# A change to a kernel

A Trainium2 kernel in Tile for eight cores. Each change is traced through the code before it is run; then its result is given, and at the end why.

## The inputs

From the reference program:

~~~python
D_MODEL = 1024
BATCH = 1
SEQ = 1024
DEPTH = 1
CHUNK = 64
N_META = 16
BLOCK = math.gcd(N_META, CHUNK)
N_MIXERS = 2
N_LAYERS_A = (DEPTH + N_MIXERS - 1) // N_MIXERS
N_LAYERS_B = DEPTH // N_MIXERS
EPS = 1e-6
D_FF = 2816
A_HEADS = 8
A_DK = D_MODEL // 2 // A_HEADS
A_DV = D_MODEL // A_HEADS
A_CONV = 4
A_QK = A_HEADS * A_DK
A_V = A_HEADS * A_DV
A_COLS = 2 * A_QK + 2 * A_V + 2 * A_HEADS
B_HEADS = 8
B_DK = 128
B_DV = D_MODEL // B_HEADS
B_F = B_HEADS * B_DK
B_I = B_HEADS * B_DV
B_COLS = 2 * B_F + 2 * B_I
kernel_name = 'hybrid_mlstm_hgrn2_macaron_trunk'
_drawn_inputs = setup_float32
def setup_float32(seed: int = 0) -> dict:
    key = jax.random.key(0)
    ks = jax.random.split(key, 16)
    f32 = jnp.float32
    x = jax.random.normal(ks[0], (BATCH, SEQ, D_MODEL), f32)
    meta_tokens = jax.random.normal(ks[1], (N_META, D_MODEL), f32)
    norm_gains = 1.0 + 0.1 * jax.random.normal(ks[2], (DEPTH, 6, D_MODEL), f32)
    ffn_w_in = jax.random.normal(ks[3], (DEPTH, 2, D_MODEL, 2 * D_FF), f32) * D_MODEL ** -0.5
    ffn_w_out = jax.random.normal(ks[4], (DEPTH, 2, D_FF, D_MODEL), f32) * D_FF ** -0.5
    a_w_in = jax.random.normal(ks[5], (N_LAYERS_A, D_MODEL, A_COLS), f32) * D_MODEL ** -0.5
    a_conv_w = jax.random.normal(ks[6], (N_LAYERS_A, A_CONV, 2 * A_QK), f32) * A_CONV ** -0.5
    a_conv_b = 0.01 * jax.random.normal(ks[7], (N_LAYERS_A, 2 * A_QK), f32)
    i_bias = 0.1 * jax.random.normal(ks[8], (N_LAYERS_A, A_HEADS), f32)
    f_bias_a = jnp.linspace(3.0, 6.0, A_HEADS, dtype=f32)[None, :] + 0.1 * jax.random.normal(ks[9], (N_LAYERS_A, A_HEADS), f32)
    a_gate_b = jnp.concatenate([i_bias, f_bias_a], axis=-1)
    a_w_out = jax.random.normal(ks[10], (N_LAYERS_A, A_V, D_MODEL), f32) * A_V ** -0.5
    b_w_in = jax.random.normal(ks[11], (N_LAYERS_B, D_MODEL, B_COLS), f32) * D_MODEL ** -0.5
    b_f_bias = 0.1 * jax.random.normal(ks[12], (N_LAYERS_B, B_F), f32)
    b_lb_raw = 0.5 * jax.random.normal(ks[13], (DEPTH, B_F), f32)
    b_g_norm = 1.0 + 0.1 * jax.random.normal(ks[14], (N_LAYERS_B, B_I), f32)
    b_w_out = jax.random.normal(ks[15], (N_LAYERS_B, B_I, D_MODEL), f32) * B_I ** -0.5
    return {'x': x, 'meta_tokens': meta_tokens, 'norm_gains': norm_gains, 'ffn_w_in': ffn_w_in,
            'ffn_w_out': ffn_w_out, 'a_w_in': a_w_in, 'a_conv_w': a_conv_w, 'a_conv_b': a_conv_b,
            'a_gate_b': a_gate_b, 'a_w_out': a_w_out, 'b_w_in': b_w_in, 'b_f_bias': b_f_bias,
            'b_lb_raw': b_lb_raw, 'b_g_norm': b_g_norm, 'b_w_out': b_w_out}
def setup_float32(seed=0):
    import zlib
    import numpy as np
    out = dict(_drawn_inputs(seed))
    spreads = {}
    factors = {'a_conv_b': 3.946}
    for name, (base, spread) in spreads.items():
        noise = np.random.default_rng([zlib.crc32(name.encode()), seed]).standard_normal(out[name].shape)
        drawn = base * np.exp(spread * noise) if base else spread * noise
        out[name] = __import__('jax').numpy.asarray(drawn.astype(out[name].dtype))
    for name, factor in factors.items():
        out[name] = (out[name] * factor).astype(out[name].dtype)
    return out
def setup_inputs():
    return {k: jnp.asarray(v).astype(jnp.bfloat16) for k, v in setup_float32(0).items()}
~~~

## The kernel

This version passes the check below. Parts that the changes do not touch are left out, as marked.

~~~python
import contextlib
import math
from concourse import mybir
import concourse.bass as bass
from concourse.libnrt import ArmIdentity
from concourse.replica_groups import get_dma_mask_from_physical
BF = mybir.dt.bfloat16
F32 = mybir.dt.float32
AF = mybir.ActivationFunctionType
ALU = mybir.AluOpType
ET = mybir.EngineType
GROUPS = [list(range(8))]
D = 1024
EPS = 1e-6
KSCALE = 8.0
NEG = -1.0e30
def core_at(arm, logical):
    return next(a.pa for a in (ArmIdentity(k, n=512) for k in range(512))
                if a.logical == logical and a.node_id_4 == arm.node_id_4)
def target(arm):
    return core_at(arm, arm.logical - arm.logical % 8)
def input_shard_spec():
    return {}
def bc(ap, axis, n):
    v = ap.unsqueeze(axis)
    shape = list(v.shape)
    shape[axis] = n
    return v.to_broadcast(shape)
def kernel(tc, ins, outs):
    nc = tc.nc
# ... lines 31 to 33 left out
    MT = [128, 128, 96]
    stack = contextlib.ExitStack()
    with stack:
        wp = stack.enter_context(tc.sbuf_pool(name="wp", bufs=1))
        cp = stack.enter_context(tc.sbuf_pool(name="cp", bufs=1))
        actp = stack.enter_context(tc.sbuf_pool(name="actp", bufs=1))
        work = stack.enter_context(tc.sbuf_pool(name="work", bufs=2))
        pp = stack.enter_context(tc.psum_pool(name="pp", bufs=8))
        def bank(name):
            return pp.tile([128, 512], F32, name=name, tag="bank")
        pid = nc.sync.partition_id()
        manual = contextlib.ExitStack()
        manual.enter_context(tc.manual_schedule(engines={ET.PE, ET.Activation, ET.DVE, ET.Pool}))
        ident = cp.tile([128, 128], BF, name="ident")
        identf = cp.tile([128, 128], F32, name="identf")
        ones_d = cp.tile([128, 128], BF, name="ones_d")
        ones_2d = cp.tile([128, 128], BF, name="ones_2d")
        onesf = cp.tile([128, 128], F32, name="onesf")
        eps = cp.tile([128, 1], F32, name="eps")
        mhalf = cp.tile([128, 1], F32, name="mhalf")
        tiny = cp.tile([128, 1], F32, name="tiny")
        logk = cp.tile([128, 1], F32, name="logk")
        nc.scalar.preload_act_table_set("silu_and_others")
        nc.vector.memset(ones_d[:], 1.0 / D)
        nc.vector.memset(identf[:], 1.0)
        nc.gpsimd.affine_select(identf[:], identf[:], [[-1, 128]], ALU.is_equal, 0.0, base=0, channel_multiplier=1)
        nc.vector.memset(eps[:], EPS)
        nc.vector.memset(mhalf[:], -0.5)
# ... lines 62 to 66 left out
        NR = [8, 8, 6]
        recv = [actp.tile([128, NR[m], 130], BF, name=f"recv{m}") for m in range(3)]
        zr = actp.tile([8, 2, 130], F32, name="zr")
        zq = actp.tile([128, 8, 130], BF, name="zq")
        vr = actp.tile([128, 8, 130], BF, name="vr")
        yr = actp.tile([128, 8, 128], BF, name="yr")
        GN = 98
        sstack = stack.enter_context(contextlib.ExitStack())
        sp_ = sstack.enter_context(tc.sbuf_pool(name="startup", bufs=1))
        ug = sp_.tile([128, 8, GN], BF, name="ug")
        gat = [sp_.tile([128, 8, 4 * GN], BF, name=f"gat{i}") for i in range(2)]
        stack_cc = stack.enter_context(contextlib.ExitStack())
        cc = stack_cc.enter_context(tc.collective(
            replica_groups=GROUPS, shared_outs=[b[:] for b in (*recv, zr, zq, vr, yr, *gat)], sems=9))
        def exchange(i, dst, src, pattern="R p S f -> S p R f", repeat=None):
            how = {"repeat": repeat} if repeat else {"rearrange": pattern}
            inc = cc.remote_dma_broadcast_einops(dst, src, remote_sem=cc.sems[i], **how)
            cc.wait_inc(cc.sems[i], inc, acquire=[dst])
        def warm(n):
            w = bank("warm")
            for _ in range(n):
                nc.tensor.matmul(w[:, 0:128], lhsT=ones_d[:], rhs=ones_d[:], start=True, stop=True, skip_group_check=True)
        warm(20)
        win0 = sp_.tile([128, 8, 2, 352], BF, name="win0")
        def xtile(name, n=128):
            return sp_.tile([128, 1024], BF, name=name, tag="xt", bufs=5)
        xt = [xtile("x0"), xtile("x1")]
        BN = [256, 4 * GN, 4 * GN]
        u1T = sp_.tile([128, 8, 256], BF, name="u1T")
        xg = xtile("xg")
        xo = xtile("xo")
        xom = xtile("xom")
        graw = sp_.tile([48, 128], BF, name="graw")
        for t in range(2):
            nc.sync.dma_start(out=xt[t][:], in_=x[128 * t:128 * t + 128, :])
        nc.scalar.dma_start(out=graw[:], in_=ins["norm_gains"][0].rearrange("i (k p) -> (i k) p", p=128))
        nc.sync.dma_start(out=xg[0:96], in_=x.rearrange("(o r) d -> o r d", r=128)[2:8, bass.ds(pid * 16, 16)])
        nc.sync.dma_start(out=xg[96:98], in_=meta[bass.ds(pid * 2, 2), :])
        wsrc = ins["ffn_w_in"][0, 0].rearrange("(k p) (h f) -> p k h f", p=128, h=2)
        for k in range(4):
            for h in range(2):
                nc.sync.dma_start(out=win0[:, 2 * k:2 * k + 2, h],
                                  in_=wsrc[:, 2 * k:2 * k + 2, h, bass.ds(pid * 352, 352)])
        nc.sync.dma_start(out=xo[:], in_=x[bass.ds(pid * 128, 128), :])
        cw = cp.tile([5, 128], BF, name="cw")
        gb = cp.tile([8, 2], BF, name="gb")
        small = [(xom[0:2], meta[bass.ds(pid * 2, 2), :])]
        for g in range(2):
            small.append((gb[:, g:g + 1], ins["a_gate_b"][0, bass.ds(pid + 8 * g, 1)].partition_broadcast(8)))
        for half in range(2):
            sl = bass.ds(pid * 64 + 512 * half, 64)
            small.append((cw[0:4, 64 * half:64 * half + 64], ins["a_conv_w"][0, :, sl]))
            small.append((cw[4:5, 64 * half:64 * half + 64], ins["a_conv_b"][0:1, sl]))
        wgr = cp.tile([128, 8, 16], BF, name="wgr")
        aw = ins["a_w_in"][0].rearrange("(k p) f -> p k f", p=128)
        nc.sync.dma_start(out=wgr[:], in_=aw[:, :, 3072:3088])
        NW = 18
        last, gate = [], []
        def wload(dst, src):
            i = nc.sync.dma_start(out=dst, in_=src)
            last.append(i)
            if gate:
                tc.add_manual_dep(
                    i.ins, gate.pop().ins.name,
                    mybir.DependencyInfo(mybir.DependencyClass.Sync, mybir.DependencyReason.DATA), reason="gate")
            depth = 4 if 40 < len(last) < 73 else 5
            if len(last) > depth:
                tc.add_manual_dep(
                    i.ins, last[-1 - depth].ins.name,
                    mybir.DependencyInfo(mybir.DependencyClass.Sync, mybir.DependencyReason.DATA), reason="depth")
        def unit(name):
            return wp.tile([128, 2048], BF, name=name, tag="W", bufs=NW)
        wout1 = [[None] * 4 for _ in range(3)]
        src1 = ins["ffn_w_out"][0, 0].rearrange("(r f) d -> f r d", r=8)
        src1b = ins["ffn_w_out"][0, 0].rearrange("(r f) d -> r f d", r=8)
        for m in range(3):
            for q in range(NR[m] // 2):
                w = unit(f"wo1_{m}_{q}")[:].rearrange("p (r d) -> p r d", r=2)
                wout1[m][q] = w
                for r in range(2):
                    if m < 2:
                        wload(w[:, r], src1[128 * m:128 * m + 128, 2 * q + r])
                    else:
                        f0 = 256 + 16 * (2 * q + r)
                        wload(w[:, r], src1b[:, f0:f0 + 16])
                    if small:
                        nc.sync.dma_start(out=small[0][0], in_=small[0][1])
                        small.pop(0)
        ain = []
        for c in range(12):
            w = unit(f"ain{c}")[:].rearrange("p (k f) -> p k f", k=8)
            ain.append(w)
            for hf in range(2):
                wload(w[:, 4 * hf:4 * hf + 4], aw[:, 4 * hf:4 * hf + 4, 256 * c:256 * c + 256])
        dq = bass.ds(pid % 4 * 256, 256)
        g5 = cp.tile([128, 256], BF, name="g5")
        nc.sync.dma_start(out=g5[:], in_=ins["norm_gains"][0, 5, dq].partition_broadcast(128))
        aout = []
        aov = ins["a_w_out"][0].rearrange("(k p) d -> p k d", p=128)
        for q in range(4):
            w = unit(f"aout{q}")[:].rearrange("p (k d) -> p k d", k=2)
            aout.append(w)
            for j in range(2):
                wload(w[:, j], aov[:, 2 * q + j])
        win2, wout2 = {}, []
        src2 = ins["ffn_w_in"][0, 1].rearrange("(k p) (h f) -> p k h f", p=128, h=2)
        src3 = ins["ffn_w_out"][0, 1].rearrange("(f p) d -> p f d", p=128)
        def load_win2(p, qs=range(2)):
            for q in qs:
                w = unit(f"wi2_{p}_{q}")[:].rearrange("p (k h f) -> p k h f", k=4, h=2)
                win2.setdefault(p, []).append(w)
                for h in range(2):
                    wload(w[:, :, h], src2[:, 4 * q:4 * q + 4, h, 256 * p:256 * p + 256])
        def load_wout2(q):
            n = min(8, 22 - 8 * q)
            w = unit(f"wo2_{q}")[:].rearrange("p (f d) -> p f d", f=8)
            wout2.append(w)
            wload(w[:, 0:n], src3[:, 8 * q:8 * q + n, dq])
# ... lines 185 to 191 left out
        gT = cp.tile([128, 6, 8], F32, name="gT")
        g1h = cp.tile([128, 8], F32, name="g1h")
# ... lines 194 to 196 left out
        def gains():
            nc.vector.tensor_copy(gT[:].rearrange("p a b -> p (a b)"), gpsb[:, 0:48])
            nc.vector.tensor_scalar(g1h[:], gT[:, 1], 0.5, None, ALU.mult)
            nc.vector.tensor_scalar(gT[:, 0], gT[:, 0], math.sqrt(D), None, ALU.mult)
        def norm_a(src, n, split=0):
            ss = work.tile([128, 2], F32, name="ss", bufs=9)
            rs = work.tile([128, 1], F32, name="rs", bufs=9)
            if split:
                sq = work.tile([128, 1024], BF, name="sq", bufs=1)
                nc.scalar.activation(sq[:n, 0:split], src[:, 0:split], AF.Square, accum_out=ss[:n, 0:1])
            if split < 1024:
                sqd = work.tile([128, 1024], BF, name="sqd", tag="xs", bufs=3)
                nc.vector.scalar_tensor_tensor(sqd[:n, split:1024], src[:, split:1024], 1.0, src[:, split:1024],
                                               ALU.mult, ALU.mult, accum_out=ss[:n, 1:2])
            if 0 < split < 1024:
                nc.gpsimd.tensor_scalar(rs[:n], ss[:n, 0:1], ss[:n, 1:2], D * EPS, ALU.add, ALU.add)
            else:
                c = 1 if split == 0 else 0
                nc.gpsimd.tensor_scalar(rs[:n], ss[:n, c:c + 1], D * EPS, None, ALU.add)
            nc.gpsimd.tensor_tensor(rs[:n], rs[:n], mhalf[:n], ALU.pow)
            return rs
        xs, tps = {}, {}
        def scale(t, src, n):
            xs[t] = work.tile([128, 1024], BF, name="xs", tag="xs", bufs=3)
            nc.vector.tensor_scalar(xs[t][:n], src, rs[t][:n], None, ALU.mult)
        def trans(t, n):
            tp = bank("tp")
            tps[t] = tp[:].bitcast(BF).rearrange("p (k t) -> p k t", k=8)
            for k in range(8):
                nc.tensor.transpose(tps[t][:, k, 0:n], xs[t][:n, 128 * k:128 * k + 128], ident[:n, :n])
        def evac(t, k0=0, k1=8):
            nc.vector.tensor_copy(u1T[:, k0:k1, 128 * t:128 * t + 128], tps[t][:, k0:k1])
        def fold(k):
            nc.vector.tensor_scalar(win0[:, k], win0[:, k], gT[:, 0, k:k + 1], None, ALU.mult)
        acts = [actp.tile([128, 8, 130], BF, name=f"act{m}", tag=f"act{m}") for m in range(3)]
        def piece_mm(m, b, pg, pu, k):
            M = MT[m]
            rhs = u1T[:, k] if b == 0 else gat[k // 4][:, 4 * b - 4:4 * b, GN * (k % 4):GN * (k % 4) + GN]
            for h, ps in ((0, pg), (1, pu)):
                nc.tensor.matmul(ps[:M, 0:BN[b]], lhsT=win0[:, k, h, 128 * m:128 * m + M], rhs=rhs,
                                 start=(k == 0), stop=(k == 7))
        def piece_ev(m, b, pg, pu):
            M = MT[m]
            sg = work.tile([128, 512], BF, name="sg", bufs=3)
            nc.scalar.activation(sg[:M, 0:BN[b]], pg[:M, 0:BN[b]], AF.Silu)
            if b == 0:
                nc.vector.tensor_tensor(
                    acts[m][:M, 0:2, 0:128], sg[:M, 0:256].rearrange("p (s t) -> p s t", t=128),
                    pu[:M, 0:256].rearrange("p (s t) -> p s t", t=128), ALU.mult)
                return
            rr = slice(4 * b - 4, 4 * b)
            g, u = (v[:M, 0:4 * GN].rearrange("p (r c) -> p r c", c=GN) for v in (sg, pu))
            nc.vector.tensor_tensor(
# ... lines 250 to 255 left out
        def b0_mm(k):
            for m in range(3):
                piece_mm(m, 0, *b0[m], k)
        rs[0] = norm_a(xt[0][:], 128, 512)
        rs[1] = norm_a(xt[1][:], 128, 512)
        warm(16)
        scale(0, xt[0][:], 128)
        trans(0, 128)
        gains()
        scale(1, xt[1][:], 128)
        warm(8)
        trans(1, 128)
# ... lines 268 to 271 left out
        evac(1, 4, 8)
        scale("g", xg[0:GN], GN)
        trans("g", GN)
        for k in range(1, 3):
# ... lines 276 to 295 left out
        xoT = cp.tile([128, 8, 130], BF, name="xoT")
# ... lines 297 to 306 left out
        def prep_res(n):
            rg = work.tile([128, 8, 130], BF, name="rg", tag="rg", bufs=1)
            rsq = work.tile([128, 8, 130], BF, name="rsq", tag="rsq", bufs=1)
            return rg, rsq
        def res_sum(rsq, n):
            sp = bank("sa")
            for d in range(8):
                nc.tensor.matmul(sp[:, 0:n], lhsT=ones_d[:], rhs=rsq[:, d, 0:n], start=(d == 0), stop=(d == 7))
            A = work.tile([128, 130], F32, name="A", tag="A", bufs=2)
            return A, lambda: nc.vector.tensor_scalar(A[:, 0:n], sp[:, 0:n], EPS, None, ALU.add)
        YG = [(0, 2), (2, 4), (4, 6), (6, 7), (7, 8)]
        DY = [(j, d - a) for j, (a, b) in enumerate(YG) for d in range(a, b)]
        def post_norm(mm, ybanks, gy, gu, res, rg, A, n, name):
            ysq = work.tile([128, 8, 130], BF, name="ysq", bufs=1)
            yg = work.tile([128, 8, 130], BF, name="yg", bufs=1)
            yx = work.tile([128, 8, 130], BF, name="yx", bufs=1)
            ygq = work.tile([128, 8, 130], BF, name="ygq", bufs=1)
            ygg = work.tile([128, 8, 130], BF, name="ygg", bufs=1)
            sp = bank("sums")
            sq = bank("sumq")
            def sumq(j):
                for d in range(*YG[j]):
                    nc.tensor.matmul(sq[:, 0:n], lhsT=ones_d[:], rhs=ysq[:, d, 0:n],
                                     start=(d == 0), stop=(d == 7), skip_group_check=True)
            def sums(j):
                for i, (st, src) in enumerate(((ones_2d, yx), (ones_d, ygq))):
                    for d in range(*YG[j]):
                        nc.tensor.matmul(sp[:, n * i:n * i + n], lhsT=st[:], rhs=src[:, d, 0:n],
                                         start=(d == 0 and i == 0), stop=(d == 7), skip_group_check=True)
            t = work.tile([128, 8, 130], BF, name="tt", bufs=1)
            ln = work.tile([128, 130], F32, name="ln")
            w = work.tile([128, 130], BF, name="w")
            r = work.tile([128, 130], BF, name="r")
            tq = work.tile([128, 130], F32, name="tq")
            last = len(YG) - 1
            def sl(j):
                return slice(*YG[j])
            def first(j):
                d0, d1 = YG[j]
                v = ybanks[j][:, 0:(d1 - d0) * n].rearrange("p (d t) -> p d t", t=n)
                nc.scalar.activation(ysq[:, sl(j), 0:n], v, AF.Square)
                nc.vector.tensor_tensor(yg[:, sl(j), 0:n], v, bc(gy[:, sl(j)], 2, n), ALU.mult)
            def second(j):
                if j == last:
                    nc.vector.tensor_tensor(ygq[:, sl(j), 0:n], yg[:, sl(j), 0:n], yg[:, sl(j), 0:n], ALU.mult)
                else:
                    nc.scalar.activation(ygq[:, sl(j), 0:n], yg[:, sl(j), 0:n], AF.Square)
                nc.vector.tensor_tensor(yx[:, sl(j), 0:n], yg[:, sl(j), 0:n], res[:, sl(j)], ALU.mult)
                nc.gpsimd.tensor_tensor(ygg[:, sl(j), 0:n], yg[:, sl(j), 0:n], bc(gu[:, sl(j)], 2, n), ALU.mult)
            for j in range(last + 1):
                mm(j)
                first(j)
                if j:
                    second(j - 1)
                if j == 3:
                    sumq(0)
                    sums(0)
            for j in range(1, last + 1):
                sumq(j)
            nc.scalar.activation(ln[:, 0:n], sq[:, 0:n], AF.Ln, bias=eps[:])
            second(last)
            for j in range(1, last):
                sums(j)
            nc.scalar.activation(w[:, 0:n], ln[:, 0:n], AF.Exp, scale=0.5)
            sums(last)
            warm(8)
            nc.vector.scalar_tensor_tensor(tq[:, 0:n], sq[:, 0:n], EPS, A[:, 0:n], ALU.add, ALU.mult)
            def tmul(eng, d0, d1):
                eng.tensor_tensor(t[:, d0:d1, 0:n], rg[:, d0:d1, 0:n], bc(w[:, 0:n], 1, d1 - d0), ALU.mult)
            def tadd(eng, d0, d1):
                eng.tensor_tensor(t[:, d0:d1, 0:n], t[:, d0:d1, 0:n], ygg[:, d0:d1, 0:n], ALU.add)
            s2 = work.tile([128, 130], F32, name="s2")
            tmul(nc.gpsimd, 6, 8)
            tadd(nc.gpsimd, 6, 8)
            tmul(nc.vector, 0, 2)
            tmul(nc.vector, 2, 4)
            tadd(nc.vector, 0, 2)
            tadd(nc.vector, 2, 4)
            tmul(nc.vector, 4, 6)
            nc.vector.tensor_tensor(tq[:, 0:n], tq[:, 0:n], sp[:, n:2 * n], ALU.add)
            tadd(nc.vector, 4, 6)
            nc.vector.tensor_tensor(s2[:, 0:n], w[:, 0:n], sp[:, 0:n], ALU.mult)
            nc.vector.scalar_tensor_tensor(s2[:, 0:n], tq[:, 0:n], -1.0, s2[:, 0:n], ALU.mult, ALU.max)
            nc.vector.tensor_tensor(s2[:, 0:n], s2[:, 0:n], tq[:, 0:n], ALU.add)
            ln2 = work.tile([128, 130], F32, name="ln2")
            rho = cp.tile([128, n], BF, name="rho" + name)
            nc.scalar.activation(ln2[:, 0:n], s2[:, 0:n], AF.Ln, bias=tiny[:])
            nc.scalar.activation(rho[:], ln2[:, 0:n], AF.Exp, scale=-0.5)
            nc.scalar.activation(r[:, 0:n], ln[:, 0:n], AF.Exp, scale=-0.5)
            rr = work.tile([128, 130], F32, name="rr")
            nc.scalar.activation(rr[:, 0:n], ln[:, 0:n], AF.Exp, scale=-1.0)
            h = cp.tile([128, 8, n], BF, name="h" + name)
            def h_fn():
                nc.vector.tensor_tensor(h[:], yg[:, :, 0:n], bc(r[:, 0:n], 1, 8), ALU.mult)
                nc.vector.tensor_tensor(h[:], h[:], res, ALU.add)
                A = work.tile([128, 130], F32, name="A", tag="A", bufs=2)
                nc.vector.tensor_tensor(A[:, 0:n], s2[:, 0:n], rr[:, 0:n], ALU.mult)
                return h, A
            return (h_fn, t, rho)
        sstack.close()
        mstack = stack.enter_context(contextlib.ExitStack())
        mx = mstack.enter_context(tc.sbuf_pool(name="mx", bufs=1, reuse_waits="tile"))
        cmask = mx.tile([128, 128], BF, name="cmask")
        nc.gpsimd.memset(cmask[:], 0.0)
        nc.gpsimd.affine_select(cmask[:], cmask[:], [[1, 128]], ALU.is_ge, -NEG, base=0, channel_multiplier=-1)
        sup = mx.tile([128, 128], F32, name="sup")
        nc.gpsimd.memset(sup[:], 1.0)
        nc.gpsimd.affine_select(sup[:], sup[:], [[1, 128]], ALU.is_gt, 0.0, base=0, channel_multiplier=-1)
        sel8 = mx.tile([128, 8, 128], BF, name="sel8")
        nc.vector.tensor_copy(sel8[:], bc(identf[:, 0:8], 2, 128))
        def padded(name, cols, dt, rows=0):
            t = mx.tile([128, cols], dt, name=name)
            nc.gpsimd.memset(t[rows:128] if rows else t[:], 0.0)
            return t
        blz = padded("bl", 130, F32)
        apz = padded("ap", 130, F32)
# ... lines 423 to 436 left out
        gbf = mx.tile([8, 2], F32, name="gbf")
        nc.vector.tensor_copy(gbf[:], gb[:])
        zero8 = mx.tile([128, 130], F32, name="zero8")
# ... lines 440 to 443 left out
        cwc = mx.tile([128, 5], F32, name="cwc")
        nc.vector.tensor_copy(cwc[:], cwpb[:, 0:5])
        cdiag = mx.tile([128, 4, 128], BF, name="cdiag")
        for j in range(4):
            nc.vector.tensor_scalar(cdiag[:, j], ident[:], cwc[:, j:j + 1], None, ALU.mult)
        v1 = mx.tile([128, 8, 129], BF, name="v1")
        vm = vmz[0:16]
        nc.gpsimd.memset(v1[:, :, 128:129], 1.0)
        nc.gpsimd.memset(vm[:, 128:129], 1.0)
        z = mx.tile([128, 3 + 16 + 1024], BF, name="z")
        nc.vector.memset(z[:, 0:3], 0.0)
        yb = [bank(f"yb{j}") for j in range(len(YG))]
        def out1_mm(m, r, d):
            nc.tensor.matmul(
                yb[DY[d][0]][:, 130 * DY[d][1]:130 * DY[d][1] + 130],
                lhsT=wout1[m][r // 2][:, r % 2, 128 * d:128 * d + 128], rhs=recv[m][:, r],
                start=(m == 0 and r == 0 and DY[d][1] == 0), stop=(m == 2 and r == NR[2] - 1), skip_group_check=True)
# ... lines 461 to 471 left out
        def out1_last(j):
            for r in range(NR[2]):
                for d in range(*YG[j]):
                    out1_mm(2, r, d)
        h1_fn, t1, rho1 = post_norm(out1_last, yb, g1h, gT[:, 2], xoT[:], rg, A1, 130, "1")
        u2 = cp.tile([128, 8, 130], BF, name="u2")
        zg = mx.tile([16, 130], F32, name="zg")
        def gates():
            zg_ps = bank("zg")
            for k in range(8):
                nc.tensor.matmul(zg_ps[:, 0:130], lhsT=wg[:, k], rhs=t1[:, k], start=(k == 0), stop=(k == 7))
            nc.vector.tensor_tensor(zg[:], zg_ps[0:16, 0:130], rho1[0:16], ALU.mult)
            exchange(3, zr[:], zg[:], "R (S g) f -> S R g f")
        def proj(dst_ps, c0, j, n, u=u2):
            for k in range(8):
                nc.tensor.matmul(dst_ps, lhsT=ain[c0 + j // 2][:, k, 128 * (j % 2):128 * (j % 2) + 128],
                                 rhs=u[:, k, 0:n], start=(k == 0 and j % 2 == 0), stop=(k == 7), skip_group_check=True)
        gi = mx.tile([8, 130], F32, name="gi")
        gf = mx.tile([8, 130], F32, name="gf")
        ga = mx.tile([8, 130], F32, name="ga")
        lf = mx.tile([8, 130], F32, name="lf")
        bl = blz[0:8]
        al = mx.tile([8, 130], F32, name="al")
        cl = mx.tile([8, 130], F32, name="cl")
        ap = apz[0:8]
        mb = mbz[0:8]
        off = mx.tile([8, 2], F32, name="off")
        cx = mx.tile([8, 2], F32, name="cx")
        am = amz[0:8, 0:16].rearrange("p (a b) -> p a b", b=2)
        dg = dgz[0:8].rearrange("p (a b) -> p a b", b=8)
        Es = mx.tile([128, 16], F32, name="Es")
        Ej = mx.tile([8, 8], F32, name="Ej")
        Ec = mx.tile([8, 1], F32, name="Ec")
        Mr = Mrz[0:8]
        Gr = Grz[0:8]
        col = mx.tile([128, 8], F32, name="col")
        amc = mx.tile([16, 1], F32, name="amc")
        ws = mx.tile([128, 8], F32, name="ws")
        wsm = mx.tile([16, 1], F32, name="wsm")
        dec = mx.tile([128, 8], F32, name="dec")
        Gc = mx.tile([128, 8], BF, name="Gc")
        emm = mx.tile([128, 8], F32, name="emm")
        W = mx.tile([128, 8, 128], BF, name="W")
        G = mx.tile([64, 8, 128], BF, name="G")
        id8 = identf[0:8, 0:8]
        E = Es[:, 7:16]
        def copy(eng, dst, src):
            if eng is nc.scalar:
                nc.scalar.activation(dst, src, AF.Copy)
            else:
                eng.tensor_copy(dst, src)
        zs = actp.tile([128, 8, 130], BF, name="zs", tag="act0")
        def qk_mm(b, u):
            ps = bank("qk")
            def mm(k):
                for jj in range(2):
                    j = 2 * b + jj
                    nc.tensor.matmul(ps[:, 130 * jj:130 * jj + 130], lhsT=ain[j // 2][:, k, 128 * (j % 2):128 * (j % 2) + 128],
                                     rhs=u[:, k], start=(k == 0 and jj == 0), stop=(k == 7), skip_group_check=True)
            return ps, mm
        def qk_all(b, u):
            ps, mm = qk_mm(b, u)
            for k in range(8):
                mm(k)
            return ps
        def qk_ev(b, ps, scaled):
            po = 64 * (b // 2)
            h0 = 4 * (b % 2)
            for odd in range(2):
                hs = slice(64 * odd, 64 * odd + 64)
                src = ps[hs, 0:260].rearrange("p (j t) -> p j t", t=130)
                dst = zs[po:po + 64, h0 + odd:h0 + odd + 3:2]
                if scaled:
                    nc.vector.tensor_tensor(dst, src, bc(rho1[hs], 1, 2), ALU.mult)
                else:
                    copy(nc.scalar, dst, src)
        qraw = mx.tile([128, 260], BF, name="qraw")
        def qk_ev_pool(b):
            po = 64 * (b // 2)
            h0 = 4 * (b % 2)
            for odd in range(2):
                hs = slice(64 * odd, 64 * odd + 64)
                nc.gpsimd.tensor_tensor(zs[po:po + 64, h0 + odd:h0 + odd + 3:2], qraw[hs].rearrange("p (j t) -> p j t", t=130),
                                        bc(rho1[hs], 1, 2), ALU.mult)
        vs = actp.tile([128, 8, 130], BF, name="vs", tag="act1")
        def v_part(b, eng, mid=lambda: None):
            ps = bank("vp")
            for jj in range(2):
                proj(ps[:, 130 * jj:130 * jj + 130], 4, 2 * b + jj, 130)
                if jj == 0:
                    mid()
            copy(eng, vs[:, 2 * b:2 * b + 2], ps[:, 0:260].rearrange("p (j t) -> p j t", t=130))
# ... lines 564 to 596 left out
        def off_mm():
            nc.tensor.matmul(offp[0:8, 1:2], lhsT=sup[0:8, 0:8], rhs=bl[:, 127:128], start=True, stop=False, skip_group_check=True)
            nc.tensor.matmul(offp[0:8, 1:2], lhsT=onesf[0:8, 0:8], rhs=bl[:, 129:130], start=False, stop=True, skip_group_check=True)
            nc.tensor.matmul(offp[0:8, 0:1], lhsT=sup[0:8, 0:8], rhs=bl[:, 129:130], start=False, stop=True, skip_group_check=True)
# ... lines 601 to 620 left out
        nc.vector.scalar_tensor_tensor(mb[:], bl[:, 0:128], off[:, 1:2], Mr[:], ALU.add, ALU.add)
        nc.scalar.activation(Gr[:], Mr[:], AF.Exp, scale=-1.0, bias=Ec[:])
        nc.scalar.activation(dec[:], dec[:], AF.Exp)
        nc.scalar.activation(ws[:], ws[:], AF.Exp)
        nc.scalar.activation(wsm[:], wsm[:], AF.Exp)
        v_part(3, nc.vector)
        nc.scalar.preload_act_table_set("silu_and_others")
        nc.gpsimd.tensor_copy(z[:, 3:19].rearrange("p (r j) -> p r j", j=2), zq[:, :, 128:130])
        for hf in range(2):
            nc.gpsimd.tensor_copy(z[:, 19 + 512 * hf:531 + 512 * hf].rearrange("p (r t) -> p r t", r=4), zq[:, 4 * hf:4 * hf + 4, 0:128])
        exchange(5, vr[:], vs[:])
        mps = []
        def w_mask(hf):
            mp = bank("mp")
            mps.append(mp)
            nc.tensor.matmul(mp[:], lhsT=ident[:], rhs=bc(cmask[:], 1, 4), start=True, stop=False, skip_group_check=True)
        def w_mm(hf):
            for c in range(4):
                nc.tensor.matmul(mps[hf][:, 128 * c:128 * c + 128], lhsT=sel8[:, 4 * hf + c], rhs=Mrz[:],
                                 start=False, stop=True, skip_group_check=True)
        def w_exp(hf, cs=range(4)):
            for c in cs:
                nc.scalar.activation(W[:, 4 * hf + c], mps[hf][:, 128 * c:128 * c + 128], AF.Exp, scale=-1.0,
                                     bias=col[:, 4 * hf + c:4 * hf + c + 1])
        qTv = qTz[:].rearrange("p (c t) -> p c t", c=8)
# ... lines 646 to 648 left out
        def conv(dst_ps, n, t0):
            for j in range(4):
                nc.tensor.matmul(dst_ps, lhsT=cdiag[:, j], rhs=z[:, t0 + j:t0 + j + n], start=(j == 0), stop=(j == 3))
        sgo = actp.tile([128, 8, 128], BF, name="sgo", tag="sgo")
        ogs = {}
        def og_half(j):
            b, jj = divmod(j, 2)
            if b not in ogs:
                ogs[b] = bank("og")
            proj(ogs[b][:, 128 * jj:128 * jj + 128], 8, j, 128)
        def og_ev(b):
            nc.scalar.activation(sgo[:, 2 * b:2 * b + 2].rearrange("p a t -> p (a t)"), ogs[b][:, 0:256], AF.Tanh, scale=0.5)
        colp2 = bank("colp2")
        nc.tensor.transpose(colp2[:].bitcast(BF)[:, 128:136], Gr[:], ident[0:8, 0:8])
# ... lines 663 to 680 left out
        rg = prep_res(128)[0]
        nc.gpsimd.tensor_tensor(rg[:, :, 0:128], h1[:, :, 0:128], bc(gT[:, 4], 2, 128), ALU.mult)
        nc.vector.tensor_copy(G[:].rearrange("p c t -> p (c t)"), gp[0:64, :])
        vmt = vmtz[:, 0:16]
        kw = mx.tile([128, 8, 64], BF, name="kw")
        kwm = kwmz[0:16, 0:64]
        PT = mx.tile([128, 8, 128], BF, name="PT")
        S = [mx.tile([64, 129], F32, name=f"S{c}") for c in range(8)]
# ... lines 689 to 697 left out
        def kt_part(hf):
            for c in range(4):
                i = 4 * hf + c
                nc.tensor.transpose(ktps[hf][:, 128 * c:128 * c + 128], kT[:, 16 + 128 * i:144 + 128 * i], ident[:])
        def kw_part(hf):
            hs = slice(4 * hf, 4 * hf + 4)
            nc.vector.tensor_tensor(kw[:, hs], ktps[hf][:, 0:512].rearrange("p (c f) -> p c f", c=4)[:, :, 0:64], bc(ws[:, hs], 2, 64), ALU.mult)
        def vt_part(hf):
            for c in range(4 * hf, 4 * hf + 4):
                nc.tensor.transpose(vtp[:, 128 * c:128 * c + 128], vr[:, c, 0:128], ident[:])
        def v1_part(hf, eng):
            copy(eng, v1[:, 4 * hf:4 * hf + 4, 0:128], vtp[:, 512 * hf:512 * hf + 512].rearrange("p (c f) -> p c f", c=4))
        def score(hf):
            sp = bank("sp")
            for c in range(4 * hf, 4 * hf + 4):
                nc.tensor.matmul(sp[:, 128 * (c % 4):128 * (c % 4) + 128], lhsT=kT[:, 16 + 128 * c:144 + 128 * c], rhs=qTv[:, c],
                                 start=(c % 4 == 0), stop=True, skip_group_check=True)
            return sp
        spb = mx.tile([128, 4, 128], BF, name="spb")
        def sp_ev():
            nc.scalar.activation(spb[:].rearrange("p c t -> p (c t)"), sps[0][:], AF.Copy)
        def pt_part0(c):
            nc.gpsimd.tensor_tensor(PT[:, c:c + 2], spb[:, c:c + 2], W[:, c:c + 2], ALU.mult)
        def pt_part1(c):
            nc.vector.tensor_tensor(PT[:, c:c + 2], sps[1][:, 128 * (c - 4):128 * (c - 2)].rearrange("p (c t) -> p c t", c=2),
                                    W[:, c:c + 2], ALU.mult)
        def qg_part(hf):
            hs = slice(4 * hf, 4 * hf + 4)
            nc.gpsimd.tensor_tensor(qg[:, hs], qT[:, hs], G[:, hs], ALU.mult)
        def dview(c, rows=64):
            if c in (-1, 6):
                o = 128 if c < 0 else 257
                return mt[0:rows, o:o + 129]
            return dps[c // 3][0:rows, 129 * (c % 3):129 * (c % 3) + 129]
        def delta(c):
            if c in (0, 3):
                dps.append(bank("dp"))
            lhsT, rhs = (kwmz[:], vmz[:]) if c < 0 else (kw[:, c:c + 2].rearrange("p a f -> p (a f)"), v1[:, c])
            nc.tensor.matmul(dview(c, 128), lhsT=lhsT, rhs=rhs, start=(c in (-1, 0, 3)), stop=True, skip_group_check=True)
        def state(c):
            last = c == 7
            dst = Sb[:, c] if last else S[c][:]
            if c == 0:
                nc.vector.tensor_copy(dst, dview(-1))
            else:
                nc.vector.scalar_tensor_tensor(dst, S[c - 1][:], dec[0:64, c - 1:c], dview(c - 1), ALU.mult, ALU.add)
        def state_b(c, eng=nc.scalar):
            copy(eng, Sb[:, c], S[c][:])
# ... lines 746 to 751 left out
        kw_part(0)
        nc.vector.tensor_scalar(kwm[:], ktm, wsm[:], None, ALU.mult)
        vt_part(0)
        vt_part(1)
# ... lines 756 to 766 left out
        v1_part(1, nc.vector)
        state_b(0, nc.gpsimd)
        sps.append(score(0))
        for c in range(3, 7):
# ... lines 771 to 779 left out
        state(2)
        state_b(1, nc.gpsimd)
        state_b(2, nc.gpsimd)
        pt_part0(0)
        pt_part0(2)
        w_exp(1)
        nc.scalar.activation(emm[:], emm[:], AF.Exp, scale=-1.0, bias=logk[:])
        state(3)
        state(4)
# ... lines 789 to 793 left out
        yT = actp.tile([128, 8, 128], BF, name="yT", tag="act0")
        ytok = mx.tile([128, 8, 128], BF, name="ytok")
        den = mx.tile([128, 8], F32, name="den")
# ... lines 797 to 811 left out
        def out_ev(g):
            c0, c1 = grp[g]
            n = c1 - c0
            ov = ops[g][:, 0:129 * n].rearrange("p (c f) -> p c f", f=129)
            dv = den[:, c0:c1]
            yield nc.vector.scalar_tensor_tensor(dv, ov[:, :, 128], -1.0, emm[:, c0:c1], ALU.mult, ALU.max)
            yield nc.vector.tensor_tensor(dv, dv, ov[:, :, 128], ALU.max)
            yield nc.vector.reciprocal(dv, dv)
            if g < 2:
                for c in range(c0, c1):
                    nc.scalar.activation(ytok[:, c], ov[:, c - c0, 0:128], AF.Copy, scale=den[:, c:c + 1])
                yield
            yield nc.vector.tensor_tensor(ytok[:, c0:c1], ov[:, :, 0:128], bc(dv, 2, 128), ALU.mult)
        yt_last = []
        def out_tp(g):
            c0, c1 = grp[g]
            ytpb = bank("ytp")[:].bitcast(BF).rearrange("p (c t) -> p c t", c=8)
            for c in range(c0, c1):
                nc.tensor.transpose(ytpb[:, c], ytok[:, c], ident[:])
            if g == 1:
                yt_last.append(nc.scalar.activation(yT[:, c0:c1], ytpb[:, c0:c1], AF.Copy))
            else:
                nc.vector.tensor_copy(yT[:, c0:c1], ytpb[:, c0:c1])
        out_mm(0)
        ev0, ev1, ev2 = out_ev(0), out_ev(1), out_ev(2)
        state(7)
        pt_part1(6)
        next(ev0)
        next(ev0)
        next(ev0)
        next(ev0)
        og_half(2)
        out_mm(1, 2)
        for _ in range(4):
            next(ev1)
            next(ev2)
        og_ev(0)
        og_half(3)
# ... lines 850 to 863 left out
        def sig(b):
            bs = slice(2 * b, 2 * b + 2)
            (nc.gpsimd if b == 3 else nc.vector).tensor_scalar(sgo[:, bs], sgo[:, bs], 0.5, 0.5, ALU.mult, ALU.add)
        sig(0)
        sig(1)
        sig(2)
        sig(3)
        mstack.close()
        fx = stack.enter_context(tc.sbuf_pool(name="fx", bufs=1, reuse_waits="tile"))
        nc.scalar.preload_act_table_set("natural_log_exp_and_others")
        YW = 129
        ybuf = [fx.tile([128, 2, 4, YW], F32, name=f"ybuf{a}") for a in range(4)]
        hbuf = [fx.tile([128, 2, 1024], BF, name=f"hbuf{a}") for a in range(4)]
        yo = actp.tile([128, 8, 128], BF, name="yo", tag="act1")
        for k in range(8):
            nc.vector.tensor_tensor(yo[:, k], yr[:, k], sgo[:, k], ALU.mult)
        ob = [bank(f"ob{j}") for j in range(len(YG))]
        def out_proj(j):
            for k in range(8):
                for d in range(*YG[j]):
                    o = 128 * DY[d][1]
                    nc.tensor.matmul(ob[j][:, o:o + 128], lhsT=aout[k // 2][:, k % 2, 128 * d:128 * d + 128],
                                     rhs=yo[:, k], start=(k == 0 and o == 0), stop=(k == 7), skip_group_check=True)
# ... lines 887 to 889 left out
        PF = [(0, 2), (2, 4), (4, 6), (6, 8), (8, 10), (10, 11)]
        act2 = [fx.tile([128, 2 * (b - a), 128], BF, name=f"act2_{a}") for a, b in PF]
        actq = [fx.tile([128, 4, 2 * (b - a), 128], BF, name=f"actq{a}") for a, b in PF]
        def in2(p):
# ... lines 894 to 899 left out
            gr = work.tile([128, 2, 128], BF, name="gr")
            ur = work.tile([128, 2, 128], BF, name="ur")
# ... lines 902 to 904 left out
            nc.scalar.activation(gr[:], gr[:], AF.Silu)
            i = next(j for j, (a, b) in enumerate(PF) if a <= p < b)
            f = 2 * (p - PF[i][0])
            nc.vector.tensor_tensor(act2[i][:, f:f + 2], gr[:], ur[:], ALU.mult)
        h2t = actp.tile([128, 1024], BF, name="h2t", tag="act0")
        stack_cc.close()
        shared = [b[:] for b in (*actq, *ybuf, *hbuf)]
        cc2 = stack.enter_context(tc.collective(replica_groups=GROUPS, shared_outs=shared, sems=12))
        sent = cc2.sems[11]
        def send(arm, to, dst, src, sem, last=False):
            masks = [get_dma_mask_from_physical(arm.pa.phys, t.phys) for t in to]
            for t, mask in zip(to, masks):
                cc2.remote_dma(dst, src, remote_sem=sem, pid=t.pnc, routing_id=t.rid, dma_engine_mask=mask, local_sem=sent)
            cc2.wait_inc(sent, sum(m.bit_count() for m in masks), acquire_for_writing=[src], block_collective=last)
        def lanes(arm, ranks):
            base = arm.logical - arm.logical % 8
            return sum(get_dma_mask_from_physical(core_at(arm, base + r).phys, arm.pa.phys).bit_count() for r in ranks)
        def arms():
            for arm in tc.SwitchCoreId([ET.Pool]):
                rank = arm.logical % 8
                yield arm, rank, arm.logical - rank
        def quad_send(i):
            for arm, rank, base in arms():
                to = [core_at(arm, base + (rank ^ j)) for j in range(1, 4)]
                send(arm, to, actq[i][:, rank % 4], act2[i][:], cc2.sems[i], rank == 0 and i == 5)
                nc.gpsimd.tensor_copy(actq[i][:, rank % 4], act2[i][:])
        def quad_wait(i):
            for arm, rank, base in arms():
                cc2.wait_inc(cc2.sems[i], lanes(arm, [rank ^ j for j in range(1, 4)]), acquire=[actq[i][:]])
        for p in range(11):
            in2(p)
            if p == 2:
                h2p = bank("h2p")
                h2pb = h2p[:].bitcast(BF)
                for k in range(8):
                    nc.tensor.transpose(h2pb[:, 128 * k:128 * k + 128], h2[:, k], ident[:])
                nc.vector.tensor_copy(h2t[:], h2pb)
                for arm, rank, base in arms():
                    if rank:
                        send(arm, [target(arm)], hbuf[rank % 4][:, rank // 4], h2t[:], cc2.sems[6])
                    else:
                        cc2.wait_inc(cc2.sems[6], lanes(arm, range(1, 8)), acquire=[h[:] for h in hbuf])
            for i, (a, b) in enumerate(PF):
                if p == b - 1:
                    if i:
                        quad_wait(i - 1)
                    quad_send(i)
        nc.scalar.preload_act_table_set("natural_log_exp_and_others")
        y2 = [bank(f"y2{a}") for a in range(4)]
        def out2(a, i):
            f0, f1 = (2 * f for f in PF[i])
            for f in range(f0, f1):
                nc.tensor.matmul(y2[a][:, 0:256], lhsT=actq[i][:, a, f - f0], rhs=wout2[f // 8][:, f % 8],
                                 start=(f == 0), stop=(f == 21))
        for a in range(2):
            for i in range(4):
                out2(a, i)
        quad_wait(5)
        for i in range(4, 6):
            for a in range(2):
                out2(a, i)
        for a in range(2, 4):
            for i in range(6):
                out2(a, i)
        yb = [fx.tile([128, YW], F32, name=f"yb{a}") for a in range(4)]
        rs2 = [fx.tile([128, 2], F32, name=f"rs2{a}") for a in range(4)]
        def columns(a, dst):
            sq = work.tile([128, 1024], BF, name="sq", bufs=1)
            nc.scalar.activation(sq[:, 0:256], y2[a][:, 0:256], AF.Square, accum_out=dst[:, YW - 1:YW])
            nc.vector.scalar_tensor_tensor(dst[:, 0:YW - 1].bitcast(BF), y2[a][:, 0:256], 0.5, g5[:], ALU.mult, ALU.mult)
        def scales(arm, a):
            cc2.wait_inc(cc2.sems[7 + a], lanes(arm, range(1, 8)), acquire=[ybuf[a][:]])
            nc.vector.reduce_sum(rs2[a][:], ybuf[a][:, :, :, YW - 1], axis=mybir.AxisListType.X)
            nc.scalar.activation(rs2[a][:], rs2[a][:], AF.Ln, scale=1.0 / D, bias=eps[:])
            nc.scalar.activation(rs2[a][:], rs2[a][:], AF.Exp, scale=-0.5)
        def finish(a, parts=1):
            yv = ybuf[a][:].rearrange("p q s c -> p (q s c)").bitcast(BF).rearrange("p (q s c) -> p q s c", q=2, s=4)
            fin = [fx.tile([128, 1024], BF, name="fin", bufs=2) for q in range(2)]
            n = 4 // parts
            for i in range(parts):
                sl, cl = slice(n * i, n * i + n), slice(256 * n * i, 256 * n * i + 256 * n)
                for q in range(2):
                    h = h2t if a == q == 0 else hbuf[a][:, q]
                    fv = fin[q][:].rearrange("p (s c) -> p s c", s=4)[:, sl]
                    if q == 0:
                        nc.vector.tensor_scalar(fv, yv[:, q, sl, 0:256], rs2[a][:, q:q + 1], None, ALU.mult)
                    else:
                        nc.scalar.activation(fv, yv[:, q, sl, 0:256], AF.Copy, scale=rs2[a][:, q:q + 1])
                    nc.vector.tensor_tensor(hbuf[a][:, q, cl], h[:, cl], fin[q][:, cl], ALU.add)
                    r = 128 * (4 * q + a)
                    (nc.scalar if q else nc.sync).dma_start(out=out[r:r + 128, cl], in_=hbuf[a][:, q, cl])
        for arm in tc.SwitchCoreId([ET.Pool, ET.DVE, ET.Activation, ET.SP]):
            rank = arm.logical % 8
            if rank:
                for a in range(4):
                    columns(a, yb[a][:])
                    send(arm, [target(arm)], ybuf[a][:, rank // 4, rank % 4], yb[a][:], cc2.sems[7 + a], a == 3)
            else:
                columns(0, ybuf[0][:, 0, 0])
                columns(1, ybuf[1][:, 0, 0])
                scales(arm, 0)
                scales(arm, 1)
                finish(0)
                columns(2, ybuf[2][:, 0, 0])
                finish(1)
                scales(arm, 2)
                columns(3, ybuf[3][:, 0, 0])
                finish(2)
                scales(arm, 3)
                finish(3, 2)
        manual.close()
~~~

## The check

Each version is built for the chip and then run in the instruction-level simulator with its race detector on. The run must end, and the outputs must be finite and agree with the reference within bounds. A version can fail by a data race, a semaphore race, a deadlock, NaN or inf, wrong values, a read of memory that it has not written, or a refusal by the build. The simulator fills memory that was never written with NaN and refuses most reads of bytes that still belong to an earlier tile. Tile gives a tile its slot at its first write; tiles of one tag take their slots in the order in which the code first writes them, while other ready work may be reordered; a deadlock over slots is found when the kernel is built. The race detector takes semaphore waits and drains, with what follows from them, as order. Queue order serves between TensorE's matmuls and transposes, except in the row-tile case below; on another engine it does not order a compute instruction's write after an earlier compute instruction's read, whatever the distance. It also counts as data races, when nothing orders them, two engines on one PSUM bank and 32-partition quadrant, reads included; two matmuls from different row tiles of one tiling mode into one bank and quadrant; and two Pool instructions in which different Q7 cores both read or both write the same 16 partitions, the cores being counted from each operand's start partition. A wait on an engine's compute instruction covers its earlier compute instructions. Most reads of SBUF or PSUM bytes last written under another tensor's name are refused, padding included.

## Change 1, to the kernel above

~~~diff
--- before.py
+++ after.py
@@ -129,7 +129,7 @@
                 tc.add_manual_dep(
                     i.ins, gate.pop().ins.name,
                     mybir.DependencyInfo(mybir.DependencyClass.Sync, mybir.DependencyReason.DATA), reason="gate")
-            depth = 4 if 40 < len(last) < 73 else 5
+            depth = 5 if len(last) <= 40 else 4 if len(last) <= 84 else 3
             if len(last) > depth:
                 tc.add_manual_dep(
                     i.ins, last[-1 - depth].ins.name,
@@ -956,10 +956,11 @@
             for f in range(f0, f1):
                 nc.tensor.matmul(y2[a][:, 0:256], lhsT=actq[i][:, a, f - f0], rhs=wout2[f // 8][:, f % 8],
                                  start=(f == 0), stop=(f == 21))
-        for a in range(2):
-            for i in range(4):
-                out2(a, i)
         quad_wait(5)
+        for i in (0, 3):
+            for a in range(2):
+                for j in range(i, i + 3 if i == 0 else i + 1):
+                    out2(a, j)
         for i in range(4, 6):
             for a in range(2):
                 out2(a, i)
@@ -977,22 +978,31 @@
             nc.vector.reduce_sum(rs2[a][:], ybuf[a][:, :, :, YW - 1], axis=mybir.AxisListType.X)
             nc.scalar.activation(rs2[a][:], rs2[a][:], AF.Ln, scale=1.0 / D, bias=eps[:])
             nc.scalar.activation(rs2[a][:], rs2[a][:], AF.Exp, scale=-0.5)
-        def finish(a, parts=1):
-            yv = ybuf[a][:].rearrange("p q s c -> p (q s c)").bitcast(BF).rearrange("p (q s c) -> p q s c", q=2, s=4)
-            fin = [fx.tile([128, 1024], BF, name="fin", bufs=2) for q in range(2)]
-            n = 4 // parts
-            for i in range(parts):
-                sl, cl = slice(n * i, n * i + n), slice(256 * n * i, 256 * n * i + 256 * n)
-                for q in range(2):
-                    h = h2t if a == q == 0 else hbuf[a][:, q]
-                    fv = fin[q][:].rearrange("p (s c) -> p s c", s=4)[:, sl]
-                    if q == 0:
-                        nc.vector.tensor_scalar(fv, yv[:, q, sl, 0:256], rs2[a][:, q:q + 1], None, ALU.mult)
-                    else:
-                        nc.scalar.activation(fv, yv[:, q, sl, 0:256], AF.Copy, scale=rs2[a][:, q:q + 1])
-                    nc.vector.tensor_tensor(hbuf[a][:, q, cl], h[:, cl], fin[q][:, cl], ALU.add)
-                    r = 128 * (4 * q + a)
-                    (nc.scalar if q else nc.sync).dma_start(out=out[r:r + 128, cl], in_=hbuf[a][:, q, cl])
+        def yview(a, q):
+            return ybuf[a][:, q].rearrange("p s c -> p (s c)").bitcast(BF).rearrange("p (s c) -> p s c", s=4)
+        def finish(a, q, how, lo=0, hi=4):
+            cl = slice(256 * lo, 256 * hi)
+            h = h2t if a == q == 0 else hbuf[a][:, q]
+            y = yview(a, q)[:, lo:hi, 0:256]
+            hv, ov = (v[:, cl].rearrange("p (s c) -> p s c", c=256) for v in (h, hbuf[a][:, q]))
+            sc = rs2[a][:, q:q + 1]
+            if how == "pool":
+                nc.gpsimd.scalar_tensor_tensor(ov, y, sc, hv, ALU.mult, ALU.add)
+            else:
+                fin = fx.tile([128, 1024], BF, name="fin", bufs=3)
+                fv = fin[:, cl].rearrange("p (s c) -> p s c", c=256)
+                if how == "act":
+                    nc.scalar.activation(fv, y, AF.Copy, scale=sc)
+                else:
+                    nc.vector.tensor_scalar(fv, y, sc, None, ALU.mult)
+                yield
+                nc.vector.tensor_tensor(ov, hv, fv, ALU.add)
+            r = 128 * (4 * q + a)
+            nc.sync.dma_start(out=out[r:r + 128, cl], in_=hbuf[a][:, q, cl])
+        def run(*gens):
+            gens = list(gens)
+            while gens:
+                gens = [g for g in gens if next(g, g) is not g]
         for arm in tc.SwitchCoreId([ET.Pool, ET.DVE, ET.Activation, ET.SP]):
             rank = arm.logical % 8
             if rank:
@@ -1000,16 +1010,17 @@
                     columns(a, yb[a][:])
                     send(arm, [target(arm)], ybuf[a][:, rank // 4, rank % 4], yb[a][:], cc2.sems[7 + a], a == 3)
             else:
-                columns(0, ybuf[0][:, 0, 0])
-                columns(1, ybuf[1][:, 0, 0])
+                for a in range(2):
+                    columns(a, ybuf[a][:, 0, 0])
                 scales(arm, 0)
                 scales(arm, 1)
-                finish(0)
+                run(finish(0, 0, "dve"), finish(0, 1, "act"))
+                run(finish(1, 1, "pool"), finish(1, 0, "dve"))
                 columns(2, ybuf[2][:, 0, 0])
-                finish(1)
                 scales(arm, 2)
                 columns(3, ybuf[3][:, 0, 0])
-                finish(2)
+                run(finish(2, 0, "dve"), finish(2, 1, "act"))
                 scales(arm, 3)
-                finish(3, 2)
+                run(finish(3, 0, "dve", 0, 2), finish(3, 1, "act", 0, 2))
+                run(finish(3, 0, "dve", 2, 4), finish(3, 1, "act", 2, 4))
         manual.close()
~~~

### Trace

1. Hunks, in order.
 - `wload`: `depth` becomes 5 up to the 40th load, 4 through the 84th, then 3. This touches only Sync edges between weight DMAs on the SP queue.
 - `out2` order: `quad_wait(5)` moves ahead of all `out2` calls, and pieces 0 to 3 run under nested loops. It touches banks `y2[0..1]`, `actq`, and `cc2.sems[5]`.
 - `finish`: becomes a generator over one (a, q). It adds `yview` and a Pool path, `fin` has `bufs=3`, and output DMAs all go on SP.
 - `run`: steps the generators in turn.
 - Rank 0 tail: a new order of `columns`, `scales` and `finish`.

2. Depth. `last.append(i)` comes first, then `if len(last) > depth` and `last[-1 - depth]`. At length 5 no edge is made, and at length 6 the edge goes to `last[0]`. At 41, depth 4 selects `last[36]`. At 73, depth was 5 and is now 4, so the target is `last[68]`. At 85, depth 3 selects `last[81]`. Every index exists and names an earlier load. Could a tighter edge close a cycle? Each edge points backward, and a slot wait of the `W` tag (18 slots) points to readers of an earlier unit. A DMA that is waited on was created before its waiter, so the edge adds no dependency on later work. Lines 185 to 191, which interleave the late loads, are left out. A backward edge stays backward whatever they hold.

3. The `out2` loops. For i=0: a=0 takes j=0,1,2, then a=1 takes j=0,1,2. For i=3: `range(3, 4)` gives j=3 for both a. Then i=4 and i=5 run for both, and a=2,3 follow with six pieces each. For a=0, f runs 0..5, 6..11, 12..15 is not the right split, since PF is in p: pieces hold f 0..3, 4..7, 8..11, 12..15, 16..19, 20..21.

4. With that corrected, each `y2[a]` sees f=0 first with `start` and f=21 last with `stop`. Interleaved groups sit in different `y2` banks, so one `start` does not clear the other group's bits. `wout2[f // 8][:, f % 8]` is unchanged.

5. Are the acquires still ahead of the reads? The p loop calls `quad_wait(i - 1)` at each later piece, which covers pieces 0 to 4. Piece 5 is acquired by `quad_wait(5)`, now earlier in the code than before. That wait needs the other cores' `quad_send(5)`, already issued inside their p loops and not dependent on any `out2`. No core waits here for something it sends later.

6. `run`. `next(g, g) is not g`: a generator that yields None is kept, and an exhausted one returns g and is dropped. The "pool" path passes no `yield`, so its first `next` runs it to the end, its DMA included. The "dve" and "act" paths yield once after the scaling, then add and send. So `run(finish(0, 0, "dve"), finish(0, 1, "act"))` emits the DVE scale, the ACT scale, the add of q=0 with its DMA, then the add of q=1 with its DMA. Nothing is lost.

7. Views. `ybuf[a][:, q]` is [128, 4, 129] F32. Flattened it is 516, as BF 1032, and split in four it is 258 per s. The slice 0:256 covers the 128 words written through `dst[:, 0:YW - 1].bitcast(BF)`, and the sum word is excluded. `hv` and `ov` are `(s c)` with c=256, giving 4 or 2 rows to match `lo:hi`.

8. Who wrote these bytes? For (0, 0), `h2t` is the source and `hbuf[0][:, 0]` is only written. Every other `hbuf[a][:, q]` comes from rank 4q+a, acquired at p == 2 under `cc2.sems[6]`. `ybuf[a][:, 0, 0]` comes from `columns`, and the other seven sections are acquired in `scales`. All four `columns(a)` calls precede `scales(arm, a)`: a=2 and a=3 are still in that order in the new tail.

9. The `fin` tag. Nine tiles minus none for Pool: (0,0), (0,1), (1,0), (2,0), (2,1), then four half-width tiles for a=3. The fourth tile reuses the slot of (0,0), whose last reader is a DVE add emitted earlier. The ninth reuses the slot of the sixth, whose add is in the preceding `run`. Half-width tiles are written and read over the same `cl`. No slot wait points forward.

10. Pool instruction: `nc.gpsimd.scalar_tensor_tensor(ov, y, sc, hv, ALU.mult, ALU.add)`. Operands are all SBUF, BF with an F32 [128, 1] scalar, and begin at partition 0, so each Q7 core stays on its own 16 partitions. The output overlaps `hv` exactly, element for element. Is this opcode legal on Pool? The kernel already uses Pool `tensor_scalar` with a pointer scalar and Pool `tensor_tensor`, but not this combined form. The Trainium skill does not say that Pool refuses it. This stays an open risk.

11. Pool's queue holds the waits on sems 7 and 8, this instruction, then the waits on 9 and 10. It needs `rs2[1]` from ACT after `scales(arm, 1)`, which waits on nothing later. Remote ranks send without waiting for anything in rank 0's tail, so no cycle arises.

12. Output DMAs. The scalar queue's DMAs move to SP, which is in the arm's engine list. The two halves of a=3 write disjoint `cl`, and no `hbuf` byte is rewritten after its DMA reads it. Tile orders each DMA after its add or Pool write.

13. Space: `fin` grows by 2048 bytes. Unpadded, printed tiles before the change: wp 73728, actp 21256, cp about 12380, work 37340, fx 67248, about 211952 bytes. The Trainium skill gives about 208 KiB usable (212992). Adding 2048 gives about 214000, above it. Padding each slot to 32 bytes adds over 1000 to either sum, which puts the passing version itself at roughly 213200, also above 212992. Since that version builds, this estimate does not fix the real limit, and left-out tiles hinder it further. It is a serious risk, not a proof.

14. Weighing. No race, cycle, unwritten read or arithmetic error appears: values differ only by one skipped BF rounding in the Pool path. What remains is a refusal by the build, over space or over the Pool opcode. The riskiest access is the Pool read of `ybuf[1][:, 1]`, closed by `acquire=[ybuf[a][:]]` in `scales(arm, 1)`. The forecast is a pass, with the build as the main doubt.

Verdict before the run: it passes the check (chance of passing: 60 in 100).

### Result

The version was refused by the build.

~~~text
ValueError: I-21820: Engine Pool is invalid for TensorScalarPtr instruction. Must be DVE. A scalar_tensor_tensor runs only on the Vector engine (DVE), and the compiler refuses the program. Use nc.vector.scalar_tensor_tensor
~~~

## Trying a fix

Step 10 left this opcode open: I-21820 refuses the "pool" branch's nc.gpsimd.scalar_tensor_tensor, a TensorScalarPtr that only DVE runs. Pool must instead multiply into fin with tensor_scalar and add with tensor_tensor, forms it already uses. Switching to nc.vector would discard the intended Pool work.

~~~diff
--- before.py
+++ after.py
@@ -987,15 +987,13 @@
             hv, ov = (v[:, cl].rearrange("p (s c) -> p s c", c=256) for v in (h, hbuf[a][:, q]))
             sc = rs2[a][:, q:q + 1]
-            if how == "pool":
-                nc.gpsimd.scalar_tensor_tensor(ov, y, sc, hv, ALU.mult, ALU.add)
+            eng = nc.gpsimd if how == "pool" else nc.vector
+            fin = fx.tile([128, 1024], BF, name="fin", bufs=3)
+            fv = fin[:, cl].rearrange("p (s c) -> p s c", c=256)
+            if how == "act":
+                nc.scalar.activation(fv, y, AF.Copy, scale=sc)
             else:
-                fin = fx.tile([128, 1024], BF, name="fin", bufs=3)
-                fv = fin[:, cl].rearrange("p (s c) -> p s c", c=256)
-                if how == "act":
-                    nc.scalar.activation(fv, y, AF.Copy, scale=sc)
-                else:
-                    nc.vector.tensor_scalar(fv, y, sc, None, ALU.mult)
-                yield
-                nc.vector.tensor_tensor(ov, hv, fv, ALU.add)
+                eng.tensor_scalar(fv, y, sc, None, ALU.mult)
+            yield
+            eng.tensor_tensor(ov, hv, fv, ALU.add)
             r = 128 * (4 * q + a)
             nc.sync.dma_start(out=out[r:r + 128, cl], in_=hbuf[a][:, q, cl])
~~~

Both Pool forms already occur in the kernel, and all operands start at partition 0. The path now takes a fin tile, making ten over three slots; each reuse waits for an earlier add, so no cycle forms. The result is rounded to BF before the add, as in the passing version. The third fin slot still costs 2048 bytes more than that version, and a refusal over space, hidden until now, is the main doubt. Chance of passing: 75 in 100.

The patched version was refused by the build.

~~~text
ValueError: Not enough space for pool "fx" with 67.875 kb per partition, max_allocated=0 in MemoryType.SB. There was 66 kb per partition left
Pool allocated at kernel.py:872
~~~

### A second try, on top of the first

The run shows that the first fault is gone: the build no longer refuses a Pool opcode, and the space fault it hid now shows. Pool "fx" asks for 67.875 kb per partition where 66 kb are left, 1.875 kb too much. A fin tile holds 1024 BF elements, 2 kb. The change raised bufs from 2 to 3, so this line sets the fault off; with two slots fx needs 65.875 kb and fits by 0.125 kb. The first patch moved Pool onto the same tag but added no slot. A repair has to return at least 1.875 kb. The ybuf, hbuf, actq and act2 tiles hold data in use, while no run(...) keeps more than two fin tiles alive, so the third slot is only slack. The Pool path, generators and new orders stay.

~~~diff
--- before.py
+++ after.py
@@ -988,5 +988,5 @@
             sc = rs2[a][:, q:q + 1]
             eng = nc.gpsimd if how == "pool" else nc.vector
-            fin = fx.tile([128, 1024], BF, name="fin", bufs=3)
+            fin = fx.tile([128, 1024], BF, name="fin", bufs=2)
             fv = fin[:, cl].rearrange("p (s c) -> p s c", c=256)
             if how == "act":
~~~

The pool then takes 65.875 kb of 66 kb. Ten fin tiles share two slots, and each run(...) creates two whose predecessors were last read by adds emitted in an earlier run. The Pool scaling of (1, 1) waits for the DVE add of (0, 0), and the scaling of (2, 0) for the add of (1, 1) or of (1, 0), whichever frees its slot first; both waits point backward. A race or a value fault hidden until the simulation remains possible, but none is visible. Chance of passing: 86 in 100.

The patched version passed the check.

The run confirms both repairs; the patched version was not run on a chip. It cures both faults: Pool keeps the scaling and the add, and `fx` fits. It gives up the third `fin` slot and the fused form. "Each `run(...)` creates two whose predecessors" is false for the first `run(...)`, whose tiles have none. The third slot is "only slack" for correctness: without it, the scaling of (1, 1) also waits for an earlier add.

## Why change 1 failed

The rule that decides the first refusal comes from its message: the engine choice alone is refused, whatever the shapes, values or queue order. Before the change, every printed call of the fused form was issued on `nc.vector`.

The second rule is that a pool's slots are reserved in full for its lifetime, so a third `fin` slot costs a whole tile even when two would do. The two slots of the passing version had kept `fx` within what was left.

On a chip. The build refuses this version, so no program exists and nothing reaches a chip.

The trace in hindsight. Step 10 reached the right line and asked whether the opcode is legal on Pool, then left the matter open, and step 14 forecast a pass. A survey of the printed calls would have sharpened the doubt: `norm_a`, `post_norm`, `state`, `out_ev` and `columns` all issue the fused form on `nc.vector`, and none on `nc.gpsimd`.

Step 11 is false in saying that Pool's queue holds the waits on sems 7 to 10. `scales` calls `wait_inc` without `block_collective`, so it executes nothing; later users of the acquired `ybuf[a]` wait, and in this arm the only such instruction on Pool is the one that reads `ybuf[1]`. Step 5 likewise treats `quad_wait(5)` as a wait in place; it gates later reads and writes of `actq[5]`.

Step 13 found the right growth of 2048 bytes, and the second run shows that it was a fault of its own. The step talked its doubt down with a false figure for `cp`: the printed tiles come to 11864 bytes, and 12380 results only if the two `rho` tiles, which are BF, are counted as F32. With that corrected the printed tiles before the change make about 211436 bytes. Its claim that the passing version is itself above 212992 therefore has no ground. By the figures of the second message, two `fin` slots leave 0.125 kb free, so a third could not fit.

To carry over. When a change moves a fused instruction such as `scalar_tensor_tensor` to another engine, establish that this engine accepts that very instruction. Legal `tensor_scalar` and `tensor_tensor` calls there do not show it. When it also adds a slot to a nearly full pool, sum the tiles at their true element sizes before discounting the estimate.
